# Rescheduling in the MLA stage (rotary query projection, attention loop, output units), plus weight-split placement at the PLE boundary and in the hybrid stage

A Trainium2 kernel in raw Bass, reviewed for correctness before it was run.

## The reference

~~~python
import math
import jax
import jax.numpy as jnp
from jax import lax
import numpy as np
D_MODEL = 1024
BATCH = 1
SEQ = 256
DEPTH = 2
PLE_DIM = 256
N_EVEN = (DEPTH + 1) // 2
N_ODD = DEPTH // 2
D_FF = 2816
NORM_EPS = 1e-6
LN_EPS = 1e-5
GM_CHUNK = 128
GM_HEADS = 8
GM_HEAD_DIM = 128
GM_WIDTH = GM_HEADS * GM_HEAD_DIM
SSD_HEAD_DIM = 64
SSD_HEADS = 16
SSD_INNER = SSD_HEADS * SSD_HEAD_DIM
SSD_GROUPS = 2
SSD_STATE = 128
SSD_CONV = 4
SSD_CHUNK = 128
SSD_CONV_CH = SSD_INNER + 2 * SSD_GROUPS * SSD_STATE
HYB_IN = 2 * GM_WIDTH + SSD_INNER + SSD_CONV_CH + SSD_HEADS
HYB_OUT = GM_WIDTH + SSD_INNER
MLA_HEADS = 16
MLA_NOPE = 128
MLA_ROPE = 64
MLA_V = 128
MLA_Q_LORA = 256
MLA_KV_LORA = 128
MLA_QK = MLA_NOPE + MLA_ROPE
MLA_IN = MLA_Q_LORA + MLA_KV_LORA + MLA_ROPE
ROPE_BASE = 10000.0
ATTN_BLOCK = 128
kernel_name = "hybrid_gmlp_ssd_mla_macaron"
def rmsnorm(x, g):
    xf = x.astype(jnp.float32)
    y = xf * lax.rsqrt(jnp.mean(xf * xf, axis=-1, keepdims=True) + NORM_EPS)
    return (y * g.astype(jnp.float32)).astype(x.dtype)
def layernorm(x, g, b):
    xf = x.astype(jnp.float32)
    mu = jnp.mean(xf, axis=-1, keepdims=True)
    xc = xf - mu
    var = jnp.mean(xc * xc, axis=-1, keepdims=True)
    y = xc * lax.rsqrt(var + LN_EPS) * g.astype(jnp.float32) + b.astype(jnp.float32)
    return y.astype(x.dtype)
def swiglu(x, w_in, w_down):
    gate, up = jnp.split(x @ w_in, 2, axis=-1)
    return (jax.nn.silu(gate) * up) @ w_down
def rope_tables(positions):
    inv = 1.0 / (ROPE_BASE ** (jnp.arange(0, MLA_ROPE, 2, dtype=jnp.float32) / MLA_ROPE))
    ang = positions.astype(jnp.float32)[..., None] * inv
    return jnp.cos(ang), jnp.sin(ang)
def apply_rope(x, cos, sin):
    shape = cos.shape[:2] + (1,) * (x.ndim - 3) + cos.shape[2:]
    c = cos.reshape(shape)
    s = sin.reshape(shape)
    x1, x2 = jnp.split(x.astype(jnp.float32), 2, axis=-1)
    return jnp.concatenate([x1 * c - x2 * s, x2 * c + x1 * s], axis=-1).astype(x.dtype)
def gmlp_spatial_gating(uv, ln_g, ln_b, w_s, b_s):
    bsz, seq, _ = uv.shape
    u, v = jnp.split(jax.nn.gelu(uv), 2, axis=-1)
    v = v.reshape(bsz, seq // GM_CHUNK, GM_CHUNK, GM_HEADS, GM_HEAD_DIM)
    v = layernorm(v, ln_g.reshape(GM_HEADS, GM_HEAD_DIM), ln_b.reshape(GM_HEADS, GM_HEAD_DIM))
    causal = jnp.tril(jnp.ones((GM_CHUNK, GM_CHUNK), dtype=bool))
    w = jnp.where(causal[None], w_s, 0).astype(v.dtype)
    mixed = jnp.einsum('hts,bcshd->bcthd', w, v) + b_s.T[None, None, :, :, None]
    return u * mixed.reshape(bsz, seq, GM_WIDTH)
def ssd_chunked_scan(x, dt, a, bmat, cmat):
    bsz, seq, nh, hp = x.shape
    f32 = jnp.float32
    r = nh // SSD_GROUPS
    nc = seq // SSD_CHUNK
    L = SSD_CHUNK
    xd = (x.astype(f32) * dt[..., None]).reshape(bsz, nc, L, SSD_GROUPS, r, hp)
    da = (dt * a).reshape(bsz, nc, L, SSD_GROUPS, r)
    bc = bmat.astype(f32).reshape(bsz, nc, L, SSD_GROUPS, SSD_STATE)
    cc = cmat.astype(f32).reshape(bsz, nc, L, SSD_GROUPS, SSD_STATE)
    a_cs = jnp.cumsum(da, axis=2)
    seg = a_cs[:, :, :, None] - a_cs[:, :, None, :]
    causal = jnp.tril(jnp.ones((L, L), dtype=bool))[:, :, None, None]
    decay = jnp.exp(jnp.where(causal, seg, -jnp.inf))
    cb = jnp.einsum('bclgn,bcsgn->bclsg', cc, bc)
    y_diag = jnp.einsum('bclsgr,bcsgrp->bclgrp', cb[..., None] * decay, xd)
    decay_to_end = jnp.exp(a_cs[:, :, -1:] - a_cs)
    states = jnp.einsum('bclgn,bclgrp->bcgrpn', bc, xd * decay_to_end[..., None])
    chunk_decay = jnp.exp(a_cs[:, :, -1])
    def step(h, inp):
        st, dec = inp
        return h * dec[..., None, None] + st, h
    h0 = jnp.zeros((bsz, SSD_GROUPS, r, hp, SSD_STATE), f32)
    _, prev = lax.scan(step, h0, (jnp.moveaxis(states, 1, 0), jnp.moveaxis(chunk_decay, 1, 0)))
    prev = jnp.moveaxis(prev, 0, 1)
    y_off = jnp.einsum('bclgn,bcgrpn->bclgrp', cc, prev) * jnp.exp(a_cs)[..., None]
    return (y_diag + y_off).reshape(bsz, seq, nh, hp).astype(x.dtype)
def ssd_mixer(zxbcdt, conv_w, conv_b, dt_bias, a_log, d_skip, norm_g):
    bsz, seq, _ = zxbcdt.shape
    z, xbc, dt = jnp.split(zxbcdt, [SSD_INNER, SSD_INNER + SSD_CONV_CH], axis=-1)
    xbc = lax.conv_general_dilated(
        xbc, conv_w[:, None, :], window_strides=(1,), padding=[(SSD_CONV - 1, 0)],
        dimension_numbers=('NWC', 'WIO', 'NWC'), feature_group_count=SSD_CONV_CH) + conv_b
    xbc = jax.nn.silu(xbc)
    xs, bmat, cmat = jnp.split(xbc, [SSD_INNER, SSD_INNER + SSD_GROUPS * SSD_STATE], axis=-1)
    dt = jax.nn.softplus(dt.astype(jnp.float32) + dt_bias.astype(jnp.float32))
    a = -jnp.exp(a_log.astype(jnp.float32))
    xs = xs.reshape(bsz, seq, SSD_HEADS, SSD_HEAD_DIM)
    y = ssd_chunked_scan(xs, dt, a,
                         bmat.reshape(bsz, seq, SSD_GROUPS, SSD_STATE),
                         cmat.reshape(bsz, seq, SSD_GROUPS, SSD_STATE))
    y = (y + d_skip[:, None] * xs).reshape(bsz, seq, SSD_INNER)
    yg = (y * jax.nn.silu(z)).reshape(bsz, seq, SSD_GROUPS, SSD_INNER // SSD_GROUPS)
    yg = rmsnorm(yg, norm_g.reshape(SSD_GROUPS, SSD_INNER // SSD_GROUPS))
    return yg.reshape(bsz, seq, SSD_INNER)
def causal_attention_blocked(q, k, v):
    bsz, seq, nh, dk = q.shape
    nb = seq // ATTN_BLOCK
    scale = dk ** -0.5
    qb = jnp.moveaxis(q.reshape(bsz, nb, ATTN_BLOCK, nh, dk), 1, 0)
    k_pos = jnp.arange(seq)
    def one_block(args):
        qi, blk = args
        s = jnp.einsum('bthd,bshd->bhts', qi, k).astype(jnp.float32) * scale
        q_pos = blk * ATTN_BLOCK + jnp.arange(ATTN_BLOCK)
        s = jnp.where(k_pos[None, :] <= q_pos[:, None], s, -jnp.inf)
        pr = jax.nn.softmax(s, axis=-1).astype(v.dtype)
        return jnp.einsum('bhts,bshd->bthd', pr, v)
    out = lax.map(one_block, (qb, jnp.arange(nb)))
    return jnp.moveaxis(out, 0, 1).reshape(bsz, seq, nh, v.shape[-1])
def mla_attention(h, w_in, q_norm_g, kv_norm_g, w_uq, w_ukv, w_out, cos, sin):
    bsz, seq, _ = h.shape
    c_q, c_kv, k_rope = jnp.split(h @ w_in, [MLA_Q_LORA, MLA_Q_LORA + MLA_KV_LORA], axis=-1)
    q = (rmsnorm(c_q, q_norm_g) @ w_uq).reshape(bsz, seq, MLA_HEADS, MLA_QK)
    q_nope, q_rope = jnp.split(q, [MLA_NOPE], axis=-1)
    q = jnp.concatenate([q_nope, apply_rope(q_rope, cos, sin)], axis=-1)
    kv = (rmsnorm(c_kv, kv_norm_g) @ w_ukv).reshape(bsz, seq, MLA_HEADS, MLA_NOPE + MLA_V)
    k_nope, v = jnp.split(kv, [MLA_NOPE], axis=-1)
    k_rope = apply_rope(k_rope, cos, sin)
    k = jnp.concatenate(
        [k_nope, jnp.broadcast_to(k_rope[:, :, None, :], (bsz, seq, MLA_HEADS, MLA_ROPE))], axis=-1)
    o = causal_attention_blocked(q, k, v)
    return o.reshape(bsz, seq, MLA_HEADS * MLA_V) @ w_out
def setup_inputs(seed: int = 0) -> dict:
    key = jax.random.key(seed)
    ks = iter(jax.random.split(key, 48))
    f32 = jnp.float32
    def nrm(shape, scale):
        return jax.random.normal(next(ks), shape, f32) * scale
    def gain(shape):
        return 1.0 + nrm(shape, 0.02)
    x = nrm((BATCH, SEQ, D_MODEL), 1.0)
    p = nrm((DEPTH, BATCH, SEQ, PLE_DIM), 1.0)
    start = jax.random.randint(next(ks), (BATCH, 1), 0, 4096, dtype=jnp.int32)
    positions = start + jnp.arange(SEQ, dtype=jnp.int32)[None, :]
    ffn1_pre_g = gain((DEPTH, D_MODEL))
    ffn1_w_in = nrm((DEPTH, D_MODEL, 2 * D_FF), D_MODEL ** -0.5)
    ffn1_w_down = nrm((DEPTH, D_FF, D_MODEL), D_FF ** -0.5)
    ffn1_post_g = gain((DEPTH, D_MODEL))
    mix_pre_g = gain((DEPTH, D_MODEL))
    mix_post_g = gain((DEPTH, D_MODEL))
    ffn2_pre_g = gain((DEPTH, D_MODEL))
    ffn2_w_in = nrm((DEPTH, D_MODEL, 2 * D_FF), D_MODEL ** -0.5)
    ffn2_w_down = nrm((DEPTH, D_FF, D_MODEL), D_FF ** -0.5)
    ffn2_post_g = gain((DEPTH, D_MODEL))
    ple_pre_g = gain((DEPTH, D_MODEL))
    ple_w_gate = nrm((DEPTH, D_MODEL, D_MODEL), D_MODEL ** -0.5)
    ple_w_proj = nrm((DEPTH, PLE_DIM, D_MODEL), PLE_DIM ** -0.5)
    ple_post_g = gain((DEPTH, D_MODEL))
    hyb_w_in = nrm((N_EVEN, D_MODEL, HYB_IN), D_MODEL ** -0.5)
    gm_ln_g = gain((N_EVEN, GM_WIDTH))
    gm_ln_b = nrm((N_EVEN, GM_WIDTH), 0.02)
    gm_w_s = nrm((N_EVEN, GM_HEADS, GM_CHUNK, GM_CHUNK), GM_CHUNK ** -0.5)
    gm_b_s = gain((N_EVEN, GM_HEADS, GM_CHUNK))
    ssd_conv_w = nrm((N_EVEN, SSD_CONV, SSD_CONV_CH), SSD_CONV ** -0.5)
    ssd_conv_b = nrm((N_EVEN, SSD_CONV_CH), 0.02)
    dt0 = jnp.exp(jax.random.uniform(next(ks), (N_EVEN, SSD_HEADS), f32,
                                     math.log(1e-3), math.log(1e-1)))
    ssd_dt_bias = dt0 + jnp.log(-jnp.expm1(-dt0))
    ssd_a_log = jnp.log(jax.random.uniform(next(ks), (N_EVEN, SSD_HEADS), f32, 1.0, 16.0))
    ssd_d = gain((N_EVEN, SSD_HEADS))
    ssd_norm_g = gain((N_EVEN, SSD_INNER))
    hyb_w_out = nrm((N_EVEN, HYB_OUT, D_MODEL), HYB_OUT ** -0.5)
    mla_w_in = nrm((N_ODD, D_MODEL, MLA_IN), D_MODEL ** -0.5)
    mla_q_norm_g = gain((N_ODD, MLA_Q_LORA))
    mla_kv_norm_g = gain((N_ODD, MLA_KV_LORA))
    mla_w_uq = nrm((N_ODD, MLA_Q_LORA, MLA_HEADS * MLA_QK), MLA_Q_LORA ** -0.5)
    mla_w_ukv = nrm((N_ODD, MLA_KV_LORA, MLA_HEADS * (MLA_NOPE + MLA_V)), MLA_KV_LORA ** -0.5)
    mla_w_out = nrm((N_ODD, MLA_HEADS * MLA_V, D_MODEL), (MLA_HEADS * MLA_V) ** -0.5)
    return {
        "x": x, "p": p, "positions": positions,
        "ffn1_pre_g": ffn1_pre_g, "ffn1_w_in": ffn1_w_in, "ffn1_w_down": ffn1_w_down,
        "ffn1_post_g": ffn1_post_g, "mix_pre_g": mix_pre_g, "mix_post_g": mix_post_g,
        "ffn2_pre_g": ffn2_pre_g, "ffn2_w_in": ffn2_w_in, "ffn2_w_down": ffn2_w_down,
        "ffn2_post_g": ffn2_post_g, "ple_pre_g": ple_pre_g, "ple_w_gate": ple_w_gate,
        "ple_w_proj": ple_w_proj, "ple_post_g": ple_post_g,
        "hyb_w_in": hyb_w_in, "gm_ln_g": gm_ln_g, "gm_ln_b": gm_ln_b, "gm_w_s": gm_w_s,
        "gm_b_s": gm_b_s, "ssd_conv_w": ssd_conv_w, "ssd_conv_b": ssd_conv_b,
        "ssd_dt_bias": ssd_dt_bias, "ssd_a_log": ssd_a_log, "ssd_d": ssd_d,
        "ssd_norm_g": ssd_norm_g, "hyb_w_out": hyb_w_out,
        "mla_w_in": mla_w_in, "mla_q_norm_g": mla_q_norm_g, "mla_kv_norm_g": mla_kv_norm_g,
        "mla_w_uq": mla_w_uq, "mla_w_ukv": mla_w_ukv, "mla_w_out": mla_w_out,
    }
def reference(x, p, positions,
              ffn1_pre_g, ffn1_w_in, ffn1_w_down, ffn1_post_g, mix_pre_g, mix_post_g,
              ffn2_pre_g, ffn2_w_in, ffn2_w_down, ffn2_post_g,
              ple_pre_g, ple_w_gate, ple_w_proj, ple_post_g,
              hyb_w_in, gm_ln_g, gm_ln_b, gm_w_s, gm_b_s,
              ssd_conv_w, ssd_conv_b, ssd_dt_bias, ssd_a_log, ssd_d, ssd_norm_g, hyb_w_out,
              mla_w_in, mla_q_norm_g, mla_kv_norm_g, mla_w_uq, mla_w_ukv, mla_w_out):
    cos, sin = rope_tables(positions)
    h = x
    for i in range(DEPTH):
        j = i // 2
        f = swiglu(rmsnorm(h, ffn1_pre_g[i]), ffn1_w_in[i], ffn1_w_down[i])
        h = h + 0.5 * rmsnorm(f, ffn1_post_g[i])
        hn = rmsnorm(h, mix_pre_g[i])
        if i % 2 == 0:
            uv, zxbcdt = jnp.split(hn @ hyb_w_in[j], [2 * GM_WIDTH], axis=-1)
            ya = gmlp_spatial_gating(uv, gm_ln_g[j], gm_ln_b[j], gm_w_s[j], gm_b_s[j])
            yb = ssd_mixer(zxbcdt, ssd_conv_w[j], ssd_conv_b[j], ssd_dt_bias[j],
                           ssd_a_log[j], ssd_d[j], ssd_norm_g[j])
            mixed = jnp.concatenate([ya, yb], axis=-1) @ hyb_w_out[j]
        else:
            mixed = mla_attention(hn, mla_w_in[j], mla_q_norm_g[j], mla_kv_norm_g[j],
                                  mla_w_uq[j], mla_w_ukv[j], mla_w_out[j], cos, sin)
        h = h + rmsnorm(mixed, mix_post_g[i])
        f = swiglu(rmsnorm(h, ffn2_pre_g[i]), ffn2_w_in[i], ffn2_w_down[i])
        h = h + 0.5 * rmsnorm(f, ffn2_post_g[i])
        gate = jax.nn.sigmoid(rmsnorm(h, ple_pre_g[i]) @ ple_w_gate[i])
        h = h + rmsnorm(gate * (p[i] @ ple_w_proj[i]), ple_post_g[i])
    return h
_drawn_inputs = setup_inputs
def setup_inputs(seed=0):
    import zlib
    import numpy as np
    out = dict(_drawn_inputs(seed))
    spreads = {}
    factors = {'ffn1_pre_g': 3.554,
     'ffn1_post_g': 4.77,
     'mix_post_g': 3.463,
     'ffn2_pre_g': 5.514,
     'ffn2_post_g': 8.0,
     'ple_pre_g': 8.0,
     'ple_post_g': 4.179,
     'gm_ln_g': 8.0,
     'gm_ln_b': 8.0,
     'gm_b_s': 8.0,
     'ssd_conv_b': 3.652,
     'ssd_d': 21.427,
     'ssd_norm_g': 5.789,
     'mla_q_norm_g': 8.0,
     'mla_kv_norm_g': 4.808}
    for name, (base, spread) in spreads.items():
        noise = np.random.default_rng([zlib.crc32(name.encode()), seed]).standard_normal(out[name].shape)
        drawn = base * np.exp(spread * noise) if base else spread * noise
        out[name] = jnp.asarray(drawn.astype(out[name].dtype))
    for name, factor in factors.items():
        out[name] = (out[name] * factor).astype(out[name].dtype)
    return out
~~~

## The kernel before

This version passed the check below.

Parts that the change does not touch are left out, as marked.

~~~python
from contextlib import ExitStack
import numpy as np
import concourse.bass as bass
from concourse import mybir
D = 1024
SEQ = 256
P = 128
D_FF = 2816
PLE = 256
BANK = 512
UNIT = 2048
RING = 5
KT = D // P
EPS = 1e-6
LN_EPS = 1e-5
CHUNK = 512
FFN_UNITS = 33
GM_W = 1024
SSD_IN = 1024
CONV_CH = 1536
HEADS = 16
NOPE, ROPE, VD = 128, 64, 128
Q_LORA, KV_LORA = 256, 128
SCALE = float((NOPE + ROPE) ** -0.5)
ROPE_BASE = 10000.0
NEG = -1.0e30
STAGES = [("ffn", 0), ("hyb", 0), ("ffn", 1), ("ple", 0), ("ffn", 2), ("mla", 0), ("ffn", 3), ("ple", 1)]
N_UNITS = {"ffn": FFN_UNITS, "hyb": 26, "ple": 5, "mla": 15}
def hybrid_trunk(nc, stages, a, out):
    f32, f32r, bf16, i32 = mybir.dt.float32, mybir.dt.float32r, mybir.dt.bfloat16, mybir.dt.int32
    ALU = mybir.AluOpType
    ACT = mybir.ActivationFunctionType
# ... lines 33 to 37 left out
    NS = len(stages)
    ctx = ExitStack()
    with ctx:
# ... lines 41 to 49 left out
        WL = place("WL", [P, RING, UNIT], f32r, offset=base)
        WH = place("WH", [P, RING, UNIT], f32r)
        x_at = at[0]
        X = place("X", [P, KT, 2, SEQ], f32r)
        XH, XL = X[:, :, 0, :], X[:, :, 1, :]
        c_at = at[0]
        CH = place("CH", [P, 16, SEQ], f32r)
        CL = place("CL", [P, 16, SEQ], f32r)
        h = place("h", [P, 2, D])
        PG = place("PG", [P, D])
        QG = place("QG", [P, D])
# ... lines 61 to 76 left out
        HH = place("HH", [P, 4, SEQ], f32r, offset=c_at)
        HL = place("HL", [P, 4, SEQ], f32r, offset=c_at + 4096)
# ... lines 79 to 83 left out
        BH = place("BH", [P, 4, SEQ], f32r, offset=c_at + 24576)
        BL = place("BL", [P, 4, SEQ], f32r, offset=c_at + 24576 + 4096)
# ... lines 86 to 89 left out
        PS = ctx.enter_context(nc.psum_tensor("PS", [P, 8, BANK], f32))
        A, B, C, T = 0, 1, 2, 3
# ... lines 92 to 94 left out
        def sem(name):
            if name not in sems:
                sems[name] = ctx.enter_context(nc.semaphore(name))
# ... lines 98 to 131 left out
        def whole(tile, n):
            return tile[:, n % RING, :]
        def product(pe, out_ap, xh, xl, wh, wl, start, stop):
            pe.matmul(out_ap, xh, wh, start=start, stop=False)
            pe.matmul(out_ap, xl, wh, start=False, stop=False)
            return pe.matmul(out_ap, xh, wl, start=False, stop=stop)
        def tok(t):
            return slice(t * P, (t + 1) * P)
        def split_done(pe, n):
# ... lines 141 to 168 left out
        SQ, RS = 0, 1
        POST_RS, POST_SQ, POST_EPS = 2, 3, 5
        def post_factor(s):
            return 0.5 if stages[s][0] == "ffn" else 1.0
        def half(a_):
            return slice(a_ * BANK, (a_ + 1) * BANK)
        def source(s, t, b):
# ... lines 176 to 223 left out
        def gained(dve, s, t, b):
# ... lines 225 to 228 left out
            if (t, b) == (0, 0):
                dve.wait_ge(sem("pg"), 16 * (s + 1))
            dve.tensor_tensor(hn[:, t, half(b)], src, PG[:, half(b)], ALU.mult).then_inc(sem("post_y"), 1)
        def post_mean(dve, s, t):
            dve.wait_ge(sem("post_sq"), 4 * s + 2 * t + 2)
# ... lines 234 to 242 left out
        def update_h(dve, s, t, b):
            dve.wait_ge(sem("post_y"), 4 * s + 2 * t + b + 1)
            dve.scalar_tensor_tensor(h[:, t, half(b)], hn[:, t, half(b)], col(s, t, POST_RS), h[:, t, half(b)],
                                     ALU.mult, ALU.add).then_inc(sem("h_new"), 1)
        def behind(dve, s, t, between=None):
            if stages[s][0] == "ple":
                for b in range(2):
# ... lines 250 to 306 left out
        def first_x_high(act, t, a_, quarters=range(4)):
# ... lines 308 to 310 left out
            for q in quarters:
# ... lines 312 to 314 left out
                ins = act.activation(XH[:, kt, tok(t)], first_x(t, a_, q), ACT.Copy, scale=qg_cols[:, kt:kt + 1])
                if a_ == 0 and q < 2:
                    ins.then_inc(sem("x_piece"), 1)
                elif q == 3:
                    ins.then_inc(sem("x_hi"), 1)
        def first_x_low(dve, t, a_, quarters=range(4)):
            for q in quarters:
                kt = 4 * a_ + q
                if a_ == 0 and q < 2:
                    dve.wait_ge(sem("x_piece"), 2 * t + q + 1)
                elif q == 2 * (1 - a_):
                    dve.wait_ge(sem("x_hi"), 2 * a_ + t + 1)
                ins = dve.scalar_tensor_tensor(XL[:, kt, tok(t)], first_x(t, a_, q),
                                               qg_cols[:, kt:kt + 1], XH[:, kt, tok(t)], ALU.mult, ALU.subtract)
                if a_ == 0 and q < 2:
                    ins.then_inc(sem("x_lo_piece"), 1)
                elif q == 3:
# ... lines 332 to 334 left out
        def boundary_act(act, s, split_to):
            m = first[s] if s < NS else n_units
            post_square(act, s - 1, 0)
            if s == NS:
                last_act(act, s - 1)
                return
            if stages[s - 1][0] == "ple":
                split_to(m + 1)
                x_high(act, s, 0, (0,))
# ... lines 344 to 385 left out
        LOADS = [(0, 0, 512), (0, 512, 1024), (0, 1024, 2048), (1, 0, 1024), (1, 1024, 2048)]
        PARTS = [(0, 0, 512), (0, 512, 1024), (0, 1024, 1536), (0, 1536, 2048),
                 (1, 0, 512), (1, 512, 1024), (1, 1024, 2048), (2, 0, 1024), (2, 1024, 2048)]
        PART_LOAD = (0, 1, 2, 2, 3, 3, 4)
        LAST_PARTS = (3, 6, 8)
# ... lines 391 to 407 left out
            first_part_hi(act, 1)
            first_x_high(act, 1, 0, (0, 1))
            first_x_high(act, 0, 0, (2, 3))
            first_part_hi(act, 2)
            first_part_hi(act, 3)
            first_x_high(act, 1, 0, (2, 3))
            first_x_high(act, 0, 1)
            first_part_hi(act, 4)
            first_x_high(act, 1, 1)
            first_part_hi(act, 5)
            first_part_hi(act, 6)
            pre_square(act, 0, 0)
            first_part_hi(act, 7)
            first_part_hi(act, 8)
            done[0] = 3
        def boundary_dve(dve, s, done, split_to):
            m = first[s] if s < NS else n_units
            before = stages[s - 1][0]
            split_to(m if before == "ple" else m + 1)
            behind(dve, s - 1, 0)
            if s == NS:
                last_dve(dve, s - 1)
                return
            if before == "ple":
                split_to(m + 1)
                x_low(dve, s, 0, (0,))
                x_low(dve, s, 0, (1,))
                ple_product(dve, s - 1, 1, 0)
                split_to(m + 2)
                gained(dve, s - 1, 1, 0)
                ple_product(dve, s - 1, 1, 1)
                split_to(m + 3)
                post_mean(dve, s - 1, 1)
                gained(dve, s - 1, 1, 1)
                updates(dve, s - 1, 1)
                x_low(dve, s, 1)
                return
            x_low(dve, s, 0, (0,))
            if stages[s][0] == "mla" or before == "hyb":
                gained(dve, s - 1, 1, 0)
            x_low(dve, s, 0, (1,))
            if stages[s][0] == "mla":
# ... lines 450 to 453 left out
                return
            if before == "hyb":
                post_mean(dve, s - 1, 1)
                gained(dve, s - 1, 1, 1)
                split_to(m + 2)
                updates(dve, s - 1, 1)
            else:
                behind(dve, s - 1, 1, lambda: split_to(m + 2))
            x_low(dve, s, 1, (0,))
            split_to(m + 3)
# ... lines 464 to 499 left out
        SLOTS = 4
        def opening_pe(pe):
            def weights(tile, j, q):
                return whole(tile, j).rearrange("p (k n) -> p k n", k=4)[:, q, :]
            def tokens(tile, j, t, q):
                return tile[:, 4 * j + q, tok(t)]
            def first_terms(t, q):
                bank = PS[:, (A, B)[t], :]
                pe.wait_ge(sem("w_part_hi"), q + 1)
                pe.wait_ge(sem("x_piece"), 2 * t + q + 1)
                pe.matmul(bank, tokens(XH, 0, t, q), weights(WH, 0, q), start=q == 0, stop=False)
                pe.wait_ge(sem("x_lo_piece"), 2 * t + q + 1)
                pe.matmul(bank, tokens(XL, 0, t, q), weights(WH, 0, q), start=False, stop=False)
                pe.wait_ge(sem("w_lo_half"), q + 1)
                pe.matmul(bank, tokens(XH, 0, t, q), weights(WL, 0, q), start=False, stop=False)
            def terms(j, t, q):
                return product(pe, PS[:, (A, B)[t], :], tokens(XH, j, t, q), tokens(XL, j, t, q),
                               weights(WH, j, q), weights(WL, j, q), False, (j, q) == (1, 3))
            first_terms(0, 0)
            transpose_x(pe, 0, 1, (0,))
# ... lines 520 to 594 left out
        def ffn_block_pe(pe, f, v, n):
# ... lines 596 to 600 left out
            for i, (part, low) in enumerate(order):
# ... lines 602 to 619 left out
                started.add(part)
        def ffn_down_pe(pe, f, n, d, t, last=False, middle=None):
            if d >= 2:
                pe.wait_ge(sem("b_lo"), block_count(f, 2 * (d - 2) + 1))
# ... lines 624 to 855 left out
        def ple_sigmoid(act, s, t, b):
# ... lines 857 to 861 left out
            act.wait_ge(sem("pre_rs"), 2 * s + t + 1)
            act.activation(gsb[:, t, half(b)], PS[:, n, :], ACT.Sigmoid, scale=col(s, t, RS)).then_inc(sem("ple_sig"), 1)
        def ple_product(dve, s, t, b):
            n = 2 * t + b
# ... lines 866 to 868 left out
        LAST = (slice(512, 768), slice(768, 1024))
        LAST_SUM = (POST_SQ + 1, POST_RS)
# ... lines 871 to 916 left out
        XBC, Z, V, UU = (0, 1, 2), (3, 8), (4, 5), (6, 7)
        P0, P1, P2, CT = 0, 4, 6, 2
        PAIR = [P0, P1, P2, P0, P2, P0, P1, P2, P0]
        NCH = CONV_CH // P
        GH = 8
        STATE = 128
# ... lines 923 to 947 left out
        acs_rows = nc.dram_tensor("acs_rows", (2, HEADS * P), f32, kind="Internal").ap()
# ... lines 949 to 959 left out
        CW, CB, BS = smc(0, 48), smc(48, 12), smc(60, 8)
        DV, DTB, ALOG = smc(68, 16), smc(84, 16), smc(100, 16)
        X0 = sm[:, 116:148]
        NA, EX, S1, S2, PO, DT, DA = (smc(148 + 32 * i, 32) for i in range(7))
        ACS = smc(372, 48)
        DTE, EA, NEGA = smc(420, 16), smc(436, 16), smc(452, 16)
        BN = Eg[:, 1, 0:2, 0:96].rearrange("p a b -> p a b")
        MV = smc(468, 32)
        RV = S1[:, 0:16]
        GQ = smc(500, 8)
        RSUM = EA[:, 0:8]
# ... lines 971 to 981 left out
        def gemm_free(pe, idx):
            before = {3: 1, 4: 3, 5: 4, 7: 5, 8: 6}
            if idx in before:
                pe.wait_ge(sem("hy_ev"), before[idx])
            if idx == 6:
                pe.wait_ge(sem("hy_dtv"), 1)
        def hyb_pe(pe, s):
# ... lines 989 to 1059 left out
            def transpose_out(src, t, done):
# ... lines 1061 to 1063 left out
                ins.then_inc(sem(done), 1)
            def out_unit(j, t):
                if j == 0:
                    pe.wait_ge(sem("hy_ya"), t + 1)
# ... lines 1068 to 1132 left out
            gemm_part(8, 1, 1)
            out_unit(0, 0)
            transpose_ya(1)
            diagonal(0, 0)
            diagonal(0, 1)
            out_unit(1, 0)
            out_unit(0, 1)
            out_unit(1, 1)
            out_unit(2, 0)
            diagonal(1, 0)
            pe.wait_ge(sem("hy_yalo"), 2)
            pe.wait_ge(sem("hy_bt"), 1)
            pe.wait_ge(sem("hy_xde"), 1)
            for g in range(2):
                ins = pe.matmul(PS[:, CT + g, :], Btok[:, g * P:(g + 1) * P], xde[:, g * BANK:(g + 1) * BANK],
                                start=True, stop=True)
            ins.then_inc(sem("hy_st"), 1)
# ... lines 1150 to 1153 left out
            ins.then_inc(sem("hy_yo"), 1)
            out_unit(2, 1)
            transpose_y(0)
            out_unit(3, 0)
            out_unit(3, 1)
            transpose_y(1)
            for j, t in ((4, 0), (4, 1), (5, 0), (5, 1), (6, 0), (7, 0), (6, 1), (7, 1)):
                out_unit(j, t)
        def hyb_act(act, s, done, split_to):
            u = first[s]
            def evacuate(idx):
# ... lines 1165 to 1169 left out
                elif idx in Z:
                    dst, f = zs[:, :, half(Z.index(idx))], ACT.Silu
                elif idx in V:
                    dst, f = vt[:, :, half(V.index(idx))], ACT.Gelu_apprx_tanh
                else:
                    if idx == UU[1]:
# ... lines 1176 to 1210 left out
            def out_high(t, base, tr, hi):
                act.wait_ge(sem(tr), t + 1)
                act.activation(CH[:, base:base + 8, tok(t)],
                               pair(CT).rearrange("p a (k n) -> p (a k) n", n=P), ACT.Copy).then_inc(sem(hi), 1)
            split_to(u + 3)
            act.wait_ge(sem("hy_small"), 48)
            act.activation(dt_hi, dt_w[:, :, :], ACT.Copy).then_inc(sem("hy_dth"), 1)
            act.activation(NEGA, ALOG, ACT.Exp)
            split_to(u + 4)
            evacuate(0)
            split_to(u + 5)
            evacuate(1)
            split_to(u + 6)
            first_tap(0)
            split_to(u + 7)
            evacuate(2)
            split_to(u + 8)
            conv_silu(0)
            first_tap(1)
            split_to(u + 9)
            evacuate(3)
            split_to(u + 10)
            conv_silu(1)
            first_tap(2)
            act.wait_ge(sem("hy_na"), 1)
            act.activation(EX, NA, ACT.Exp).then_inc(sem("hy_ex"), 1)
            split_to(u + 11)
            evacuate(4)
            split_to(u + 12)
            split_to(u + 13)
            evacuate(5)
            conv_silu(2)
            split_to(u + 14)
            offsets()
            split_to(u + 15)
            evacuate(6)
            split_to(u + 16)
            split_to(u + 17)
            evacuate(7)
            act.wait_ge(sem("hy_bc"), 1)
            act.activation(Btok[:, :], PS[:, C, 0:2 * P], ACT.Copy).then_inc(sem("hy_bt"), 1)
            split_to(u + 18)
            decay(0)
            act.activation(DTE, DTE, ACT.Exp)
            act.activation(EA, ACS[:, HEADS:2 * HEADS], ACT.Exp).then_inc(sem("hy_dte"), 1)
            decay(1)
            def squares(t):
# ... lines 1258 to 1262 left out
                for g in range(2):
                    act.activation(junk[:, g * BANK:(g + 1) * BANK], xs[:, t, g * BANK:(g + 1) * BANK], ACT.Square,
                                   accum_out=GQ[:, 2 * t + g:2 * t + g + 1]).then_inc(sem("hy_ysq"), 1)
            out_high(0, 0, "hy_trya", "hy_yahi")
# ... lines 1267 to 1282 left out
        def hyb_dve(dve, s, done, split_to):
# ... lines 1284 to 1351 left out
            def out_low(t, base, hi, lo):
                dve.wait_ge(sem(hi), t + 1)
                dve.tensor_tensor(CL[:, base:base + 8, tok(t)], pair(CT).rearrange("p a (k n) -> p (a k) n", n=P),
                                  CH[:, base:base + 8, tok(t)], ALU.subtract).then_inc(sem(lo), 1)
            def gated(t):
                dve.wait_ge(sem("hy_yd"), 2 * t + 2)
# ... lines 1358 to 1515 left out
        HALF = ROPE // 2
# ... lines 1517 to 1527 left out
        qr = hn
        cn = place("cn", [P, 2, BANK], offset=c_at)
        cTH = place("cTH", [P, 3, SEQ], f32r, offset=c_at + 4096)
        cTL = place("cTL", [P, 3, SEQ], f32r, offset=c_at + 4096 + 3072)
        cg = place("cg", [P, Q_LORA + KV_LORA], offset=c_at + 10240)
        ra = place("ra", [P, HEADS, HALF], offset=c_at + 12288)
# ... lines 1534 to 1538 left out
        LSQ, LRS = msm[:, 0:4], msm[:, 4:8]
        NMX, SUM = msm[:, 8:72], msm[:, 72:136]
        MAXS = msm[:, 136:200]
        for name in ("ml_in", "ml_cm", "ml_cg", "ml_sq", "ml_rs", "ml_cn", "ml_tr", "ml_chi", "ml_clo", "ml_krT",
                     "ml_S", "ml_mx", "ml_nm", "ml_exp", "ml_P", "ml_PT", "ml_PTe", "ml_O", "ml_Ohi", "ml_Olo",
                     "ml_qr", "ml_ms", "ml_kr", "ml_krr", "ml_krt", "ml_rhi", "ml_R", "rope_pos", "rope_arg", "rope_sin", "ml_X", "ml_XA", "ml_XD"):
            sem(name)
        PA, PB, PC, PD = (4, 5), (6, 7), (0, 1), (2, 3)
        ROPE0, V00, V01, ROPE1, V10, V11, Q0, Q1, R0, K0, K1, K2, K3, Q2, Q3, R1 = range(16)
        PIECES = [(PA, "turn", None), (PB, "act", None), (PC, "act", None), (PD, "turn", 2), (PB, "act", None),
                  (PC, "act", 3), (PB, "act", None), (PA, "act", 4), (PD, "stack", None), (PC, "act", None),
                  (PB, "act", None), (PA, "act", None), (PB, "dve", 5), (PA, "act", None), (PB, "act", 6),
                  (PB, "stack", None)]
        DONE = {"turn": "ml_qr", "act": "ml_XA", "dve": "ml_XD", "stack": "ml_R"}
        def piece_view(n):
            lo = PIECES[n][0][0]
            return PS[:, lo:lo + 2, :]
        def piece_emptied(pe, n):
            for m in range(n - 1, -1, -1):
                if PIECES[m][0] == PIECES[n][0]:
                    who = PIECES[m][1]
                    pe.wait_ge(sem(DONE[who]), sum(PIECES[i][1] == who for i in range(m + 1)))
                    return
        def piece_ready(eng, s, n):
            if PIECES[n][2] is None:
                eng.wait_ge(sem("ml_X"), sum(PIECES[i][2] is None for i in range(n + 1)))
            else:
                eng.wait_ge(sem("w_used"), first[s] + PIECES[n][2] + 1)
        def piece_filled(ins, n):
            ins.then_inc(sem("ml_X" if PIECES[n][2] is None else "w_used"), 1)
        def mla_pe(pe, s):
            u = first[s]
# ... lines 1571 to 1575 left out
            def transpose_rotary_key():
                pe.wait_ge(sem("ml_krr"), 1)
                piece_emptied(pe, K0)
                for t in range(2):
                    ins = pe.transpose(PS[:, PC[0], tok(t)], cn[:, t, 384:512], ident[:, :])
                ins.then_inc(sem("ml_krt"), 1)
            for j, t in lagged(range(2)):
                if (j, t) == (0, 1):
                    transpose_x(pe, s, 1, (1,))
                split_done(pe, u + j)
                wh = whole(WH, u + j).rearrange("p (k n) -> p k n", k=4)
                wl = whole(WL, u + j).rearrange("p (k n) -> p k n", k=4)
                x_there(pe, s, t, j)
                for q in range(4):
                    if (j, t, q) == (1, 0, 2):
                        transpose_x(pe, s, 1, (0,))
                    if (j, t, q) == (1, 1, 2):
                        transpose_latents(0)
                    kt = 4 * j + q
                    ins = product(pe, PS[:, 2 * t, 0:448], XH[:, kt, tok(t)], XL[:, kt, tok(t)],
                                  wh[:, q, 0:448], wl[:, q, 0:448], kt == 0, kt == KT - 1)
                if t == 1:
                    ins.then_inc(sem("w_used"), 1)
                elif j == 1:
                    ins.then_inc(sem("ml_in"), 1)
            def rope_queries(t):
                n = (ROPE0, ROPE1)[t]
                pe.wait_ge(sem("ml_clo"), t + 1)
                if t:
                    pe.wait_ge(sem("ml_kr"), 2)
                split_done(pe, u + 2)
                wh = whole(WH, u + 2).rearrange("p (k n) -> p k n", k=2)
                wl = whole(WL, u + 2).rearrange("p (k n) -> p k n", k=2)
                for c in range(2):
                    for q in range(2):
                        ins = product(pe, PS[:, PIECES[n][0][c], :], cTH[:, q, tok(t)], cTL[:, q, tok(t)],
                                      wh[:, q, c * BANK:(c + 1) * BANK], wl[:, q, c * BANK:(c + 1) * BANK],
                                      q == 0, q == 1)
                piece_filled(ins, n)
            def values(t, part):
                n = ((V00, V01), (V10, V11))[t][part]
                piece_emptied(pe, n)
                if n == V01:
                    pe.wait_ge(sem("ml_kr"), 1)
                split_done(pe, u + 3)
                for c in range(2):
                    cols = slice((2 * part + c) * BANK, (2 * part + c + 1) * BANK)
                    ins = product(pe, PS[:, PIECES[n][0][c], :], cTH[:, 2, tok(t)], cTL[:, 2, tok(t)],
                                  whole(WH, u + 3)[:, cols], whole(WL, u + 3)[:, cols], True, True)
                piece_filled(ins, n)
            def turned(n, unit, kts, h0, base, middle=None):
                piece_emptied(pe, n)
                if n == K0:
                    pe.wait_ge(sem("ml_krT"), 1)
                split_done(pe, unit)
                wh = whole(WH, unit).rearrange("p (k n) -> p k n", k=kts)
                wl = whole(WL, unit).rearrange("p (k n) -> p k n", k=kts)
                for r in range(4):
                    if r == 2 and middle is not None:
                        middle()
                    out_ap = PS[:, PIECES[n][0][r // 2], (r % 2) * SEQ:(r % 2 + 1) * SEQ]
                    w = slice((h0 + r) * P, (h0 + r + 1) * P)
                    for q in range(kts):
                        ins = product(pe, out_ap, wh[:, q, w], wl[:, q, w], cTH[:, base + q, :], cTL[:, base + q, :],
                                      q == 0, q == kts - 1)
                piece_filled(ins, n)
            def transpose_ropes(part):
                n = (R0, R1)[part]
                piece_emptied(pe, n)
                pe.wait_ge(sem("ml_qr"), 2)
                for r in range(4):
                    for t in range(2):
                        w = (4 * part + r) * P
                        ins = pe.transpose(PS[:, PIECES[n][0][r // 2], (r % 2) * SEQ + t * P:(r % 2) * SEQ + (t + 1) * P],
                                           qr[:, t, w:w + P], ident[:, :])
                piece_filled(ins, n)
# ... lines 1652 to 1662 left out
            queries(0, transpose_rotary_key)
            queries(1, lambda: transpose_ropes(0))
            keys(0)
            keys(1)
            def scores(hd):
                if hd >= 2:
                    pe.wait_ge(sem("ml_mx"), hd - 1)
                for t in range(2):
                    n = (t + 1) * P
                    dst = PS[:, hd % 2, t * P:t * P + n]
                    pe.matmul(dst, qT[:, hd, tok(t)], kT[:, hd, 0:n], start=True, stop=False)
                    for part in range(2):
                        ins = pe.matmul(dst, qrS[hd // 8][:, hd % 8, tok(t)], krS[:, part, 0:n],
                                        start=False, stop=part == 1)
                ins.then_inc(sem("ml_S"), 1)
            def transpose_probabilities(hd):
# ... lines 1679 to 1684 left out
            def weighted_values(hd):
                pe.wait_ge(sem("ml_PTe"), hd + 1)
                if hd % 2 == 0 and hd:
                    pe.wait_ge(sem("ml_Olo"), hd // 2)
                lo = (hd % 2) * SEQ
                w = slice(hd * VD, (hd + 1) * VD)
                pe.matmul(PS[:, T, lo:lo + SEQ], vv[:, 0, w], pT[:, hd % 2, 0:SEQ], start=True, stop=False)
                ins = pe.matmul(PS[:, T, lo + P:lo + SEQ], vv[:, 1, w], pT[:, hd % 2, SEQ:3 * P], start=False, stop=True)
                ins.then_inc(sem("ml_O"), 1)
            def out_unit(j, t):
                pe.wait_ge(sem("ml_Olo"), j + 1)
                wide(pe, u + 7 + j, t, 4 + 2 * t, CH, CL, 2 * j, j == 0, j == 7, "out_done" if j == 7 else None,
                     middle=next_x(pe, s) if (j, t) == (7, 1) else None)
            def wait_emptied(upto):
                pe.wait_ge(sem("ml_XA"), sum(who == "act" for _, who, _ in PIECES[:upto + 1]))
                pe.wait_ge(sem("ml_XD"), sum(who == "dve" for _, who, _ in PIECES[:upto + 1]))
                pe.wait_ge(sem("ml_R"), sum(who == "stack" for _, who, _ in PIECES[:upto + 1]))
            wait_emptied(K0)
            scores(0)
            scores(1)
            keys(2)
            for j in range(8):
                transpose_probabilities(2 * j)
                if j < 7:
                    scores(2 * j + 2)
                if j == 0:
                    keys(3)
                if j == 1:
                    queries(3)
                    wait_emptied(Q2)
                if 0 < j < 7:
                    out_unit(j - 1, 0)
                if j == 7:
                    out_unit(5, 1)
                transpose_probabilities(2 * j + 1)
                if j < 7:
                    scores(2 * j + 3)
                weighted_values(2 * j)
                if j == 0:
                    queries(2)
                if j == 1:
                    transpose_ropes(1)
                if j == 2:
                    wait_emptied(R1)
                if 1 < j < 7:
                    out_unit(j - 2, 1)
                weighted_values(2 * j + 1)
            out_unit(6, 0)
            out_unit(7, 0)
            out_unit(6, 1)
            out_unit(7, 1)
        def empty(n, op):
            def four(tile, h0):
                return tile[:, h0:h0 + 4, :].rearrange("p (a h) n -> p a (h n)", a=2)
            if n in (V00, V01, V10, V11):
                t, part = n // V10, n % 2 == (0 if n < V10 else 1)
                dst = vv[:, t, part * 1024:(part + 1) * 1024].rearrange("p (a n) -> p a n", a=2)
            elif n in (K0, K1, K2, K3):
                dst = four(kT, 4 * (n - K0))
            else:
                dst = four(qT, 4 * (Q0, Q1, Q2, Q3).index(n))
            return op(dst, piece_view(n))
        def stacked(part, odd):
            own, other = (slice(ROPE, P), slice(0, ROPE)) if odd else (slice(0, ROPE), slice(ROPE, P))
            src = piece_view((R0, R1)[part]).rearrange("p a (r n) -> p (a r) n", n=SEQ)[own]
            return src, qrS[part][own, odd:8:2, :], qrS[part][other, odd:8:2, :]
        def mla_act(act, s, done, split_to):
# ... lines 1752 to 1766 left out
            def latents_high(t):
                act.wait_ge(sem("ml_tr"), t + 1)
                act.activation(cTH[:, :, tok(t)], PS[:, 2 * t + 1, 0:384].rearrange("p (k n) -> p k n", n=P), ACT.Copy)\
                   .then_inc(sem("ml_chi"), 1)
            def take(n):
                piece_ready(act, s, n)
                empty(n, lambda dst, src: act.activation(dst, src, ACT.Copy)).then_inc(sem("ml_XA"), 1)
            def rotary_key_high():
                act.wait_ge(sem("ml_krt"), 1)
                act.activation(krS[:, 0, :], PS[:, PC[0], 0:SEQ], ACT.Copy).then_inc(sem("ml_rhi"), 1)
            def ropes_high(part):
                piece_ready(act, s, (R0, R1)[part])
                for odd in range(2):
                    src, high, _ = stacked(part, odd)
# ... lines 1781 to 1796 left out
            take(Q0)
            ropes_high(0)
            take(Q1)
            take(K0)
            load_table(act, ACT.Exp)
            def exponentials(hd):
                act.wait_ge(sem("ml_nm"), hd + 1)
                for t in range(2):
                    p = pr[:, hd % 2, t * P:t * P + (t + 1) * P]
                    c = 2 * hd + t
                    ins = act.activation(p, p, ACT.Exp, bias=NMX[:, c:c + 1], scale=SCALE, accum_out=SUM[:, c:c + 1])
                ins.then_inc(sem("ml_exp"), 1)
            def copy_pT(hd):
                act.wait_ge(sem("ml_PT"), hd + 1)
                if hd >= 2:
                    act.wait_ge(sem("ml_O"), hd - 1)
                act.activation(pT[:, hd % 2, :], PS[:, C, 0:3 * P], ACT.Copy).then_inc(sem("ml_PTe"), 1)
            exponentials(0)
            take(K1)
            exponentials(1)
            take(K2)
            for j in range(8):
                copy_pT(2 * j)
                if j == 2:
                    ropes_high(1)
                if j < 7:
                    exponentials(2 * j + 2)
                if j == 1:
                    take(Q3)
                else:
                    split_to(u + 8 + j if j else u + 7)
                copy_pT(2 * j + 1)
                if j < 7:
                    exponentials(2 * j + 3)
                if j == 0:
                    split_to(u + 8)
                act.wait_ge(sem("ml_O"), 2 * j + 2)
                act.activation(CH[:, 2 * j:2 * j + 2, :], PS[:, T, :].rearrange("p (k n) -> p k n", n=SEQ), ACT.Copy)\
                   .then_inc(sem("ml_Ohi"), 1)
                if j == 1:
                    split_to(u + 9)
                if j == 0:
                    take(Q2)
            split_to(u + 16)
        def mla_dve(dve, s, done, split_to):
            u = first[s]
            def rotate(x, y, t, n, tmp):
                c = cosT[:, t, :].unsqueeze(1).broadcast_to([P, n, HALF])
                sn = sinT[:, t, :].unsqueeze(1).broadcast_to([P, n, HALF])
                w, x_, y_, z_ = (m[:, 0:n, :] for m in tmp)
                def two(v):
                    return v.rearrange("p (b n) h -> p b n h", b=2)
                c, sn, w, x_, y_, z_ = (two(v) for v in (c, sn, w, x_, y_, z_))
                x0, x1, y0, y1 = x[:, :, :, 0, :], x[:, :, :, 1, :], y[:, :, :, 0, :], y[:, :, :, 1, :]
                dve.tensor_tensor(w, x0, c, ALU.mult)
# ... lines 1852 to 1869 left out
            def latents_low(t):
                dve.wait_ge(sem("ml_chi"), t + 1)
                dve.tensor_tensor(cTL[:, :, tok(t)], PS[:, 2 * t + 1, 0:384].rearrange("p (k n) -> p k n", n=P),
                                  cTH[:, :, tok(t)], ALU.subtract).then_inc(sem("ml_clo"), 1)
            def turn(t):
                n = (ROPE0, ROPE1)[t]
# ... lines 1876 to 1906 left out
            def rotary_key_low():
                dve.wait_ge(sem("ml_rhi"), 1)
                dve.tensor_tensor(krS[:, 1, :], PS[:, PC[0], 0:SEQ], krS[:, 0, :], ALU.subtract)\
                   .then_inc(sem("ml_krT"), 1)
            def ropes_low(part):
                for odd in range(2):
                    dve.wait_ge(sem("ml_rhi"), 2 * part + odd + 2)
# ... lines 1914 to 1923 left out
            latent_means(1)
            latents(1)
            latents_low(1)
            split_to(u + 4)
            turn(0)
            turn(1)
            rotary_key_low()
            split_to(u + 5)
            ropes_low(0)
            dve.wait_ge(sem("ml_cm"), 1)
            maxima(0)
            maxima(1)
            normalise(0)
            split_to(u + 6)
            normalise(1)
            for j in range(8):
                if j < 7:
                    maxima(2 * j + 2)
                    if j == 2:
                        ropes_low(1)
                    normalise(2 * j + 2)
                if j == 0:
                    take(K3)
                if j:
                    split_to(u + 7 + j)
                if j < 7:
                    maxima(2 * j + 3)
                    normalise(2 * j + 3)
                split_to(u + 7 + j)
                dve.wait_ge(sem("ml_Ohi"), j + 1)
                dve.tensor_tensor(CL[:, 2 * j:2 * j + 2, :], PS[:, T, :].rearrange("p (k n) -> p k n", n=SEQ),
                                  CH[:, 2 * j:2 * j + 2, :], ALU.subtract).then_inc(sem("ml_Olo"), 1)
            split_to(u + 15)
        def mla_early(pool):
            link(pool, "pool_chain", pool.memset(cmask[:, :], 0.0))
            pool.affine_select(out=cmask[:, P:2 * P], in_=cmask[:, P:2 * P], compare_op=ALU.is_ge, fill=NEG,
                               base=0, pattern=[[-1, P]], channel_multiplier=1).then_inc(sem("ml_cm"), 1)
            pool.dma_start(cg[:, 0:Q_LORA], a["q_g"].partition_broadcast(P)).then_inc(sem("ml_cg"), 16)
            pool.dma_start(cg[:, Q_LORA:Q_LORA + KV_LORA], a["kv_g"].partition_broadcast(P)).then_inc(sem("ml_cg"), 16)
        def mla_pool(pool, s):
            for t in range(2):
                pool.wait_ge(sem("ml_ms"), t + 1)
                both = LRS[:, t:t + 3:2]
                link(pool, "pool_chain", pool.tensor_tensor(both, both, nhalf[:, 0:2], ALU.pow))
                pool.tensor_scalar(both, both, col(s, t, RS), None, ALU.mult).then_inc(sem("ml_rs"), 1)
                if t == 0:
                    inverse_rms(pool, s, 1)
# ... lines 1971 to 1995 left out
        MAGIC = 1.5 * 2.0 ** 23
        LIMIT = 3.1415925
# ... lines 1998 to 2030 left out
        PES = {"ffn": ffn_pe, "ple": ple_pe, "hyb": hyb_pe, "mla": mla_pe}
        ACTS = {"ffn": ffn_act, "ple": ple_act, "hyb": hyb_act, "mla": mla_act}
        DVES = {"ffn": ffn_dve, "ple": ple_dve, "hyb": hyb_dve, "mla": mla_dve}
        POOL = {"ffn": ffn_pool, "ple": lambda pool, s: None, "hyb": hyb_pool, "mla": mla_pool}
        block = ctx.enter_context(nc.Block())
        @block.sync
        def _(sp):
            def load_x(t, b):
                sp.dma_start(h[:, t, half(b)], a["x"][tok(t), half(b)]).then_inc(sem(f"x_in{t}{b}"), 16)
            load_x(0, 0)
            load_x(1, 0)
# ... lines 2042 to 2048 left out
            for t in range(2):
                for b in range(2):
                    h_ready(sp, NS, t, b)
                    sp.dma_start(out[tok(t), half(b)], h[:, t, half(b)]).then_inc(sem("stored"), 16)
            sp.wait_ge(sem("stored"), 64)
        @block.gpsimd
# ... lines 2055 to 2106 left out
def units_of(w, kts, cols):
    K, N = w.shape
# ... lines 2109 to 2180 left out
def kernel(**inputs):
# ... lines 2182 to 2195 left out
    aps = {n: nc.dram_tensor(n, v.shape, mybir.dt.from_np(v.dtype), kind="ExternalInput").ap()
           for n, v in arrays.items()}
    out = nc.dram_tensor("out", (SEQ, D), mybir.dt.float32, kind="ExternalOutput").ap()
# ... lines 2199 to 2202 left out
~~~

## The change

The change aims to shorten engine stalls without changing any arithmetic. The rotary query projection starts its products with the high latent half as soon as that half exists, and adds the low-half terms once they arrive. The attention loop issues the third head's scores before the first probability transpose, moves the output-projection units into other gaps, and empties the second rotary piece one trip earlier. Two weight splits move to places where ScalarE or VectorE would otherwise be waiting.

~~~diff
--- before.py
+++ after.py
@@ -422,10 +422,13 @@
             done[0] = 3
         def boundary_dve(dve, s, done, split_to):
             m = first[s] if s < NS else n_units
             before = stages[s - 1][0]
-            split_to(m if before == "ple" else m + 1)
-            behind(dve, s - 1, 0)
+            if before == "ple":
+                behind(dve, s - 1, 0, lambda: split_to(m))
+            else:
+                split_to(m + 1)
+                behind(dve, s - 1, 0)
             if s == NS:
                 last_dve(dve, s - 1)
                 return
             if before == "ple":
@@ -1231,11 +1234,11 @@
             evacuate(3)
             split_to(u + 10)
             conv_silu(1)
             first_tap(2)
+            split_to(u + 11)
             act.wait_ge(sem("hy_na"), 1)
             act.activation(EX, NA, ACT.Exp).then_inc(sem("hy_ex"), 1)
-            split_to(u + 11)
             evacuate(4)
             split_to(u + 12)
             split_to(u + 13)
             evacuate(5)
@@ -1599,19 +1602,24 @@
                 elif j == 1:
                     ins.then_inc(sem("ml_in"), 1)
             def rope_queries(t):
                 n = (ROPE0, ROPE1)[t]
-                pe.wait_ge(sem("ml_clo"), t + 1)
+                pe.wait_ge(sem("ml_chi"), t + 1)
                 if t:
                     pe.wait_ge(sem("ml_kr"), 2)
                 split_done(pe, u + 2)
                 wh = whole(WH, u + 2).rearrange("p (k n) -> p k n", k=2)
                 wl = whole(WL, u + 2).rearrange("p (k n) -> p k n", k=2)
                 for c in range(2):
                     for q in range(2):
-                        ins = product(pe, PS[:, PIECES[n][0][c], :], cTH[:, q, tok(t)], cTL[:, q, tok(t)],
-                                      wh[:, q, c * BANK:(c + 1) * BANK], wl[:, q, c * BANK:(c + 1) * BANK],
-                                      q == 0, q == 1)
+                        for w in (wh, wl):
+                            pe.matmul(PS[:, PIECES[n][0][c], :], cTH[:, q, tok(t)], w[:, q, half(c)],
+                                      start=q == 0 and w is wh, stop=False)
+                pe.wait_ge(sem("ml_clo"), t + 1)
+                for c in range(2):
+                    for q in range(2):
+                        ins = pe.matmul(PS[:, PIECES[n][0][c], :], cTL[:, q, tok(t)], wh[:, q, half(c)],
+                                        start=False, stop=q == 1)
                 piece_filled(ins, n)
             def values(t, part):
                 n = ((V00, V01), (V10, V11))[t][part]
                 piece_emptied(pe, n)
@@ -1702,33 +1710,32 @@
             wait_emptied(K0)
             scores(0)
             scores(1)
             keys(2)
+            scores(2)
             for j in range(8):
                 transpose_probabilities(2 * j)
-                if j < 7:
+                if 0 < j < 7:
                     scores(2 * j + 2)
                 if j == 0:
                     keys(3)
                 if j == 1:
                     queries(3)
                     wait_emptied(Q2)
-                if 0 < j < 7:
-                    out_unit(j - 1, 0)
-                if j == 7:
-                    out_unit(5, 1)
+                if j == 2:
+                    wait_emptied(R1)
+                if j > 1:
+                    out_unit(j - 2, 1)
                 transpose_probabilities(2 * j + 1)
                 if j < 7:
                     scores(2 * j + 3)
                 weighted_values(2 * j)
                 if j == 0:
                     queries(2)
                 if j == 1:
                     transpose_ropes(1)
-                if j == 2:
-                    wait_emptied(R1)
-                if 1 < j < 7:
-                    out_unit(j - 2, 1)
+                if 0 < j < 7:
+                    out_unit(j - 1, 0)
                 weighted_values(2 * j + 1)
             out_unit(6, 0)
             out_unit(7, 0)
             out_unit(6, 1)
@@ -1816,10 +1823,8 @@
             exponentials(1)
             take(K2)
             for j in range(8):
                 copy_pT(2 * j)
-                if j == 2:
-                    ropes_high(1)
                 if j < 7:
                     exponentials(2 * j + 2)
                 if j == 1:
                     take(Q3)
@@ -1829,8 +1834,10 @@
                 if j < 7:
                     exponentials(2 * j + 3)
                 if j == 0:
                     split_to(u + 8)
+                if j == 1:
+                    ropes_high(1)
                 act.wait_ge(sem("ml_O"), 2 * j + 2)
                 act.activation(CH[:, 2 * j:2 * j + 2, :], PS[:, T, :].rearrange("p (k n) -> p k n", n=SEQ), ACT.Copy)\
                    .then_inc(sem("ml_Ohi"), 1)
                 if j == 1:
@@ -1938,18 +1945,18 @@
             normalise(1)
             for j in range(8):
                 if j < 7:
                     maxima(2 * j + 2)
-                    if j == 2:
-                        ropes_low(1)
                     normalise(2 * j + 2)
                 if j == 0:
                     take(K3)
                 if j:
                     split_to(u + 7 + j)
                 if j < 7:
                     maxima(2 * j + 3)
                     normalise(2 * j + 3)
+                if j == 1:
+                    ropes_low(1)
                 split_to(u + 7 + j)
                 dve.wait_ge(sem("ml_Ohi"), j + 1)
                 dve.tensor_tensor(CL[:, 2 * j:2 * j + 2, :], PS[:, T, :].rearrange("p (k n) -> p k n", n=SEQ),
                                   CH[:, 2 * j:2 * j + 2, :], ALU.subtract).then_inc(sem("ml_Olo"), 1)
~~~

## The check

The check is the build for the chip, then a run in the instruction-level simulator with its race detector on. The run must end, and the outputs must be finite and agree with the reference within bounds. The ways it can end:

A. it passes
B. a data race: two accesses to the same memory (SBUF, PSUM or DRAM) that nothing orders, a PSUM bank conflict among them
C. a semaphore race: a wait that different increments can meet, or an increment or clear that is not ordered with a wait and can change what the wait sees
D. deadlock or hang: instructions wait on each other for ever, whether the build finds the cycle, the simulator stops, or the run times out
E. NaN or inf turns up in an output or on the way
F. wrong values: finite, but they differ from the reference by more than the check allows
G. a read of memory that was never written or still holds another tile's data, or an access out of bounds
H. the build refuses the kernel: no space, an operand or instruction that the hardware rules do not allow, or a check of the builder such as low-precision accumulation
I. the chip stops the program with an error

## The review, before the run

**Rotary queries, arithmetic.** The new loops add `cTH*wh`, `cTH*wl` and `cTL*wh`, the same three terms as `product`. Only `q == 0 and w is wh` starts a group. The two open groups lie in different banks, so neither start clears the other. `half(c)` selects the old columns. `cTL` is read only after `ml_clo >= t+1`. Safe.

**Rotary queries, banks.** This place deserves the least trust.
- For t=0 the piece is PA, banks 4 and 5, which the latents do not use. The next writer of bank 1 is V01, which follows the `ml_clo` wait at the end of `rope_queries(0)`.
- For t=1 the piece is `PIECES[ROPE1]`, PD, banks 2 and 3. `latents_low(1)` on VectorE reads `PS[:, 2 * t + 1, 0:384]`, which is bank 3.
- The old `ml_clo >= 2` wait at the top ordered that read before the matmul with c=1. Now PE enters on `ml_chi >= 2`, the same event that releases `latents_low(1)`. The `ml_clo` wait comes after bank 3 has been overwritten.

Two other waits could still order the pair.
- `ml_kr >= 2` frees the raw key in bank 2. Its producer is not shown. The visible VectorE calls have no separate key step between `latents_low(1)` and `turn(1)`. A ScalarE copy would not by itself cover a VectorE read.
- `split_done(pe, u + 3)` in `values(0, 0)` helps only if VectorE splits unit u+3 after `latents_low(1)`. `split_to(n)` appears to include unit n. `rotary_key_low` needs the middle of `queries(0)`, which needs u+4, yet only `split_to(u + 4)` stands before it. So the call after `latents_low(1)` is for u+4, and u+3 was probably split earlier in hidden lines.

If neither wait helps, a PE write and a VectorE read of bank 3 are unordered. The Trainium skill's PSUM page says such an overlap is a collision that the hardware does not arbitrate.

**Scores moved ahead.** Heads 0, 1, 2 come before the loop, 3 on trip 0, then 4 to 15: sixteen in order.
- `scores(2)` reuses bank 0 after `ml_mx >= 1`.
- `maxima(2)` rewrites `pr[:, 0]`, which `transpose_probabilities(0)` reads. Formerly `ml_S >= 3` implied that transpose was finished; now it does not. An explicit `ml_PT` wait in the hidden `maxima` would close this. The author's style (`copy_pT` waits on `ml_O` although PE order already gave it) makes one likely.

**Output units.** t=0 runs 0..5 on trips 1..6, and t=1 runs 0..5 on trips 2..7. Units 6 and 7 follow.
- Banks 4 and 5 open after `wait_emptied(Q2)`. Banks 6 and 7 open after `wait_emptied(R1)`, now just before `out_unit(0, 1)`.
- `out_unit(j-1, 0)` needs `ml_Olo >= j`, given at the end of VectorE trip j-1.
- Unit u+7 is used after u+5 (K3) and u+6 (Q3), so `w_used` keeps its order.

**Second rotary piece.** PE fills R1 on trip 1 after `weighted_values(2)`, once ScalarE has taken Q3. ScalarE reaches `ropes_high(1)` after `exponentials(5)`, and VectorE reaches `ropes_low(1)` after `normalise(5)`. Their inputs `scores(5)` and R1 both precede `weighted_values(3)`, so no cycle forms. `scores(8)` on trip 3 follows `wait_emptied(R1)`.

**Hybrid split.** `evacuate(3)` comes first on ScalarE, so units u+6 and u+7 are already used and split. Ring slot u+6 is therefore free for u+11, and waiting for `hy_na` later closes no loop.

**PLE boundary.** If the hidden PLE branch of `behind` ignores `between`, the later `split_to(m + 1)` catches up. If it calls it, unit m belongs to the next stage and is not needed sooner.

**Numerics, shapes.** Only the summation order changes; there are no new shapes or dtypes.

Chances: A 0.36, B 0.54, C 0.01, D 0.05, E 0.005, F 0.015, G 0.01, H 0.005, I 0.005.

Forecast: B

## The result

The version failed with a data race.

~~~text
PsumBankConflict: PSUM bank conflict (core 0): PE WRITE(PS) and the earlier DVE READ(PS) both use PSUM bank 3, partitions 0-31, and nothing orders them: the earlier instruction is DVE instruction #725 and engine PE is only synchronized with DVE instructions through #724. Two engines may not access one 2048-byte PSUM bank within the same 32-partition quadrant at the same time, reads included and whether or not their bytes overlap (here partitions 0-127 on DVE and 0-127 on PE): the bank is one single-ported RAM per partition and the hardware does not arbitrate. On trn2 the NEFF runs to completion and NRT reports TRAINIUM_NC_ERROR_TYPE_PSUM_COLLISION (NRT_EXEC_COMPLETED_WITH_ERR, code 1004), a colliding read can return corrupted data and a colliding Activation or DVE write is mostly dropped; measured for every pairing of a PE write, an Activation read or write and a DVE read or write in one block, clean across quadrants and across banks. Order the two with a semaphore wait, or put them on different banks. (neuron-cc's scheduler fences such pairs, in a pass concourse does not run; Tile serializes the accesses to each PSUM bank.)
Prior Instruction I-3439 : DVE TensorTensor wait:S[ml_chi]>=2 out=[dt.float32r@cTL_121_set+128:[[768, 128], [256, 3], [1, 128]]] in=[dt.float32@PS_set+1536:[[4096, 128], [1, 384]], dt.float32r@cTH_120_set+128:[[768, 128], [256, 3], [1, 128]]] op=AluOpType.subtract  update:S[ml_clo]++1
Current Instruction I-8535 :  PE Matmult out=[dt.float32@PS_set+1536:[[4096, 128], [1, 512]]] in=[dt.float32r@WH_51_set+4608:[[10240, 128], [1, 512]], dt.float32r@cTH_120_set+128:[[768, 128], [1, 128]]] start_tensor_calc=True stop_tensor_calc=False tile_size=(128, 128) tile_position=(0, 0) 
~~~

## The repair

A later version passed the same check. Against the failing version:

~~~diff
--- before.py
+++ after.py
@@ -1597,30 +1597,33 @@
                     kt = 4 * j + q
                     ins = product(pe, PS[:, 2 * t, 0:448], XH[:, kt, tok(t)], XL[:, kt, tok(t)],
                                   wh[:, q, 0:448], wl[:, q, 0:448], kt == 0, kt == KT - 1)
                 if t == 1:
                     ins.then_inc(sem("w_used"), 1)
                 elif j == 1:
                     ins.then_inc(sem("ml_in"), 1)
             def rope_queries(t):
                 n = (ROPE0, ROPE1)[t]
-                pe.wait_ge(sem("ml_chi"), t + 1)
-                if t:
+                if t == 0:
+                    pe.wait_ge(sem("ml_chi"), 1)
+                else:
+                    pe.wait_ge(sem("ml_clo"), 2)
                     pe.wait_ge(sem("ml_kr"), 2)
                 split_done(pe, u + 2)
                 wh = whole(WH, u + 2).rearrange("p (k n) -> p k n", k=2)
                 wl = whole(WL, u + 2).rearrange("p (k n) -> p k n", k=2)
                 for c in range(2):
                     for q in range(2):
                         for w in (wh, wl):
                             pe.matmul(PS[:, PIECES[n][0][c], :], cTH[:, q, tok(t)], w[:, q, half(c)],
                                       start=q == 0 and w is wh, stop=False)
-                pe.wait_ge(sem("ml_clo"), t + 1)
+                if t == 0:
+                    pe.wait_ge(sem("ml_clo"), 1)
                 for c in range(2):
                     for q in range(2):
                         ins = pe.matmul(PS[:, PIECES[n][0][c], :], cTL[:, q, tok(t)], wh[:, q, half(c)],
                                         start=False, stop=q == 1)
                 piece_filled(ins, n)
             def values(t, part):
                 n = ((V00, V01), (V10, V11))[t][part]
                 piece_emptied(pe, n)
                 if n == V01:
~~~

## Which parts matter

Each of these was run through the same check:

- only the part of the repair at lines 1606 to 1607 (from `pe.wait_ge(sem("ml_chi"), t + 1)`) of the failing version: passed the check
- only the part of the repair at lines 1617 to 1617 (from `pe.wait_ge(sem("ml_clo"), t + 1)`) of the failing version: failed with a data race, as before

## Why

**The fault.** Before the change, `pe.wait_ge(sem("ml_clo"), t + 1)` at the top of `rope_queries` did two jobs. It told PE that the low latent half `cTL` was written. It also told PE that VectorE had finished reading the transposed latents from PSUM. The change replaced it with `pe.wait_ge(sem("ml_chi"), t + 1)` and moved the `ml_clo` wait below the loops that use `cTH`. The first job survives the move; for t=1 the second does not.

For t=1 the output banks come from `PIECES[ROPE1]`, which is `PD = (2, 3)`. `latents_low(1)` reads `PS[:, 2 * t + 1, 0:384]`, and 2·1+1 is bank 3. For t=0 the output is `PA = (4, 5)` while `latents_low(0)` reads bank 1, so no bank is shared.

**The message.**
- The prior instruction is a VectorE TensorTensor with `wait:S[ml_chi]>=2`, input `PS_set+1536` and `update:S[ml_clo]++1`. Since 1536 is 3·512, it reads bank 3, and the output offset 128 in `cTL` is token tile 1. This is `latents_low(1)`.
- The current instruction writes `PS_set+1536` with `start_tensor_calc=True` and reads `cTH` at offset 128 and `WH` at offset 4608. That offset is 2·2048 + 512: ring slot 2, columns of c=1, q=0. The stages before `mla` hold 33+26+33+5+33 = 130 units, so unit u+2 is 132, and 132 mod 5 is 2.
- This is therefore the fifth matmul of `rope_queries(1)`, after the four with c=0, and the first to touch bank 3.

ScalarE's `ml_chi` reaching 2 releases `latents_low(1)` on VectorE and the first wait of `rope_queries(1)` on PE. The remaining waits are `ml_kr >= 2` and `split_done(pe, u + 2)`. The tool says PE was synchronised only through VectorE instruction #724, while the read is #725. No wait passed so far covered that read, and the later `ml_clo` wait comes after the write.

**The repair.** Two parts were run separately.
- The part at lines 1606 to 1607 passed alone. For t=1 it puts `pe.wait_ge(sem("ml_clo"), 2)` ahead of every matmul. `latents_low(1)` itself makes that increment on completion, so the bank 3 read ends before the bank 3 write begins. This is a real ordering, not a silenced check. For t=0 it keeps the early start on `ml_chi`.
- The part at line 1617 failed alone with a data race. It only limits the later wait to t=0. With the first part in place the later wait is already met for t=1, so this is tidying. Without the first part it removes the only `ml_clo` wait in `rope_queries(1)`, which would also leave the reads of `cTL` without that wait.

The repair gives up the early start for t=1. Issuing only the c=0 high terms, on bank 2, before the `ml_clo` wait might keep some of it; not run.

Everything else in the change has nothing to do with the failure: the score and output-unit order, the move of `ropes_high(1)` and `ropes_low(1)`, and the two weight-split moves. The repaired version keeps all of it and passes.

**Not settled.** The evidence does not name VectorE instruction #724 or say which wait brought PE up to it. It does not say whether the run of line 1617 alone reported the same pair of instructions.

## On a chip

Yes, it could do harm on a chip: the Trainium skill's PSUM page says a TensorE write and a VectorE read of one bank and quadrant at the same time raise `PSUM_COLLISION`, end with status 1004 and mostly return wrong data to the reader. The code adds a second harm: a matmul with `start=True` landing first would replace the transposed latents that `latents_low(1)` has still to read. Whether the two overlap in real timing is not shown.

## The review in hindsight

The review named the fault and the letter. The deciding step was to map t=1 to its banks (`PIECES[ROPE1]` is PD, banks 2 and 3) and set this beside the VectorE read of bank 3. It then observed: "Now PE enters on `ml_chi >= 2`, the same event that releases `latents_low(1)`." It also saw that t=0 is not exposed, which is the distinction the repair draws.

It then asked whether another wait might still order the pair, and considered `ml_kr` and `split_done(pe, u + 3)`. Their producers are in lines left out, so it kept a sizeable chance of passing. The tool closes that question: PE stood at VectorE instruction #724, one short of the read.

The other open point, `scores(2)` moved ahead while `pr[:, 0]` is in use, was left as likely guarded. The repaired version keeps that order and passes, which agrees. No real flaw shows.

## What to carry to other kernels

When a wait is moved later or replaced by an earlier event, list everything the old wait ordered: not only the data it announced but also the PSUM banks its producer was still reading. Work this out per trip with real bank numbers, because one trip may share a bank with the earlier reader while another does not. Two engines released by the same increment are not ordered with each other by it, and the PSUM page's rule is to guard by bank and quadrant, not by address.
